# A change to a kernel

A Trainium2 kernel in raw Bass. Each change is traced through the code before it is run; then its result is given, and at the end why.

## The inputs

From the reference program:

~~~python
D_MODEL = 1024
BATCH = 1
SEQ = 512
DEPTH = 2
CHUNK = 64
HEAD_DIM = 64
ROPE_THETA = 10000.0
EPS = 1e-6
NEG_INF = -1e30
A_Q_HEADS = 8
A_KV_HEADS = 2
A_WINDOW = 128
A_WIN_CHUNKS = A_WINDOW // CHUNK
B_HEADS = 8
B_PREV_CHUNKS = 8
B_MAX_REL = 128
C_HEADS = 8
C_V_DIM = 2 * HEAD_DIM
Q_BLOCK = 128
A_Q = A_Q_HEADS * HEAD_DIM
A_KV = A_KV_HEADS * HEAD_DIM
A_W = A_Q
B_W = B_HEADS * HEAD_DIM
EVEN_IN = A_Q + 2 * A_KV + A_W + 4 * B_W
EVEN_MIX = A_W + B_W
C_QK = C_HEADS * 2 * HEAD_DIM
C_W = C_HEADS * C_V_DIM
ODD_IN = 2 * C_QK + 2 * C_W
N_EVEN = (DEPTH + 1) // 2
N_ODD = DEPTH // 2
EVEN_SIZES = (A_Q, A_KV, A_KV, A_W, B_W, B_W, B_W, B_W)
N_A_LAYERS = DEPTH // 2
N_B_LAYERS = DEPTH - N_A_LAYERS
DN_ALPHA = (2 * DEPTH) ** 0.25
DN_BETA = (8 * DEPTH) ** -0.25
SSD_EXPAND = 2
SSD_D_INNER = SSD_EXPAND * D_MODEL
SSD_HEAD_DIM = 64
SSD_N_HEADS = SSD_D_INNER // SSD_HEAD_DIM
SSD_N_GROUPS = 8
SSD_HEADS_PER_GROUP = SSD_N_HEADS // SSD_N_GROUPS
SSD_D_STATE = 128
def setup_inputs(seed=0):
    out = dict(first_inputs(seed))
    for name, value in second_inputs(seed + 1).items():
        if name != "x":
            out[name + "_2"] = value
    return out
def setup_inputs(seed=0):
    import zlib
    import numpy as np
    out = dict(_drawn_inputs(seed))
    spreads = {}
    factors = {'ev_norm': 8.0,
     'ev_a_q_norm': 8.0,
     'ev_a_k_norm': 8.0,
     'ev_a_sinks': 8.0,
     'ev_b_q_norm': 8.0,
     'ev_b_k_norm': 8.0,
     'od_norm': 3.398,
     'od_q_norm': 6.374,
     'od_k_norm': 6.62,
     'od_lambda_k1': 3.255,
     'od_lambda_k2': 5.13,
     'od_subln': 7.354,
     'ssd_conv_b_2': 50.256,
     'ssd_D_2': 27.32,
     'ssd_norm_g_2': 25.755,
     'kv_norm_g_2': 8.0,
     'kv_up_k_2': 2.795,
     'q_norm_g_2': 8.0,
     'ffn_conv_b_2': 6.657}
    for name, (base, spread) in spreads.items():
        noise = np.random.default_rng([zlib.crc32(name.encode()), seed]).standard_normal(out[name].shape)
        drawn = base * np.exp(spread * noise) if base else spread * noise
        out[name] = __import__('jax').numpy.asarray(drawn.astype(out[name].dtype))
    for name, factor in factors.items():
        out[name] = (out[name] * factor).astype(out[name].dtype)
    return out
~~~

## The kernel

This version passes the check below. Parts that the changes do not touch are left out, as marked.

~~~python
import math
from contextlib import ExitStack
from dataclasses import dataclass, field
import concourse.bass as bass
from concourse import mybir
import numpy as np
F32 = mybir.dt.float32
F32R = mybir.dt.float32r
I32 = mybir.dt.int32
ACT = mybir.ActivationFunctionType
ALU = mybir.AluOpType
AX = mybir.AxisListType
# ... lines 13 to 39 left out
def cols(ap, k, n=128):
    return ap[:, k * n:(k + 1) * n]
def blocks(ap, n):
    return ap.rearrange("p (a b) -> p a b", b=n)
STEPS = {
    "pe": ("mm", "mm_half", "mm_tok", "ones", "blk", "score", "flip", "pv", "feat", "va_t", "dt_t", "cumsum",
           "bc_t", "x_t", "cb", "u_mm", "cum_t", "cum_b", "y_mm"),
    "act": ("w_hi", "table", "sq", "ln", "rs", "split_hi", "gate", "va_in", "qsq", "exp", "sink", "flip_a",
            "sub_sq", "lam_e", "conv0", "z_in", "xsilu", "zsilu", "bt", "u_in", "cc_e", "sg_e", "dt_in", "dt_abs",
            "dt_e", "dt_ln", "a_exp", "ct_hi", "sel", "wend_e", "gsq", "gln", "grs", "msq", "ln_out", "ln_hi", "csq",
            "f0", "fsilu", "sine", "lat", "q_in", "v_a", "head_hi", "gate_in", "gate_s"),
    "dve": ("nrm", "split_lo", "v_in", "va_out", "bias_s", "bias_m", "neg_sink", "neg_g", "qk_n", "rope_add",
            "mask", "add_b", "mn", "sink_mn", "flip_d", "sink_x", "sums", "rec", "o_n", "y_g", "res_add", "acc",
            "lam_m", "lam_r", "lam_d", "lam_o", "sub_g", "sub_e", "sub_a", "rec2", "mix_c", "mix_d", "tap", "xs",
# ... lines 54 to 64 left out
LENGTHS = {"mm": 681, "mm_half": 362, "mm_tok": 681, "ones": 857, "blk": 857, "turn0": 2000, "turn1": 2000, "cumsum": 960, "bc_t": 330, "dt_t": 270,
           "cb": 896, "cum_b": 240, "cum_t": 900, "sel": 210, "y_mm": 1750, "w_hi": 1048, "table": 1283, "conv0": 778, "f0": 778, "ln": 680,
           "exp": 0, "lam_e": 204, "sub_sq": 570, "sink": 283, "ln_out": 803, "dt_abs": 309, "dt_e": 309,
           "dt_ln": 309, "a_exp": 213, "wend_e": 311, "bt": 480, "nrm": 747, "qk_n": 750, "tap": 749, "ftap": 749,
           "y_d": 746, "gnrm": 746, "mask": 112, "bias_s": 285, "bias_m": 112, "neg_sink": 101, "neg_g": 101,
           "sink_mn": 159, "sink_x": 159, "sums": 168, "rec": 177, "rec2": 152, "mix_c": 160, "sub_e": 160,
           "sub_a": 160, "lam_m": 216, "lam_r": 220, "lam_d": 160, "lam_o": 154, "sub_g": 142, "xs": 418, "seg": 343,
# ... lines 72 to 77 left out
        self.ap, self.freed, self.idle = ap, [], True
class Use:
    def __init__(self, slot):
        self.slot, self.ap, self.freed, self.ready = slot, slot.ap, slot.freed, []
        slot.freed, slot.idle = [], False
    def release(self, *ends):
        self.slot.freed, self.slot.idle = list(ends), True
class Shared:
    def __init__(self, use):
        self.use, self.ap, self.left, self.ends = use, use.ap, 2, []
    def release(self, *ends):
        self.ends += ends
        self.left -= 1
        if not self.left:
            self.use.release(*self.ends)
# ... lines 93 to 97 left out
def ring(aps, freed=()):
    out = Ring([Slot(a) for a in aps])
    for s in out.slots:
        s.freed = list(freed)
# ... lines 102 to 131 left out
class Plan:
    def __init__(self, mem, T, weights):
# ... lines 134 to 141 left out
        self.ends = {}
# ... lines 143 to 145 left out
        self.at, self.ob = Ring(slots[3:6]), Ring(slots[6:8])
        self.pj3, self.ob3 = Ring(slots[0:3]), Ring(slots[5:8])
        self.tmp, self.long = ring(mem["tmp"]), ring(mem["long"])
# ... lines 149 to 174 left out
    def length(self, kind, o):
# ... lines 176 to 190 left out
        if kind in ("mn", "flip_d", "add_b", "mix_d", "head_lo", "down_lo"):
# ... lines 192 to 201 left out
        self.ends[step] = t + (PE_DEEP if name == "pe" else DMA_DEEP + 750 * (kind[:4] == "w_in") if kind in DMA else 0)
# ... lines 203 to 207 left out
    def start(self, rank, gen, last=False):
        task = Task(rank, gen, last)
        at = next((i for i, t in enumerate(self.tasks) if t.rank > rank), len(self.tasks))
        self.tasks.insert(at, task)
        try:
            self.forward(task)
        except StopIteration:
            self.tasks.remove(task)
    def run(self, *gens):
        for rank, gen in gens:
            self.start(rank, gen)
        while any(not (t.last and gens) for t in self.tasks):
            best, at = None, 0.0
            moved = False
            for task in list(self.tasks):
                while callable(task.step) and task.step():
# ... lines 224 to 247 left out
    def taken(self, ring):
        while not ring.free():
            yield ring.free
        return self.take(ring)
# ... lines 252 to 292 left out
    def weight(self, src):
        n = self.ask(src)
        while self.nsplit <= n:
            yield lambda: self.nsplit > n
        return self.w[n]
    def proj_g(self, x, srcs):
        u = Unit((yield from self.taken(self.pj)))
        k0, total = 0, sum(s.shape[1] for s in srcs)
        for src in srcs:
            w = yield from self.weight(src)
            for k in range(src.shape[1]):
                kk = k0 + k
                while x.t[kk] is None:
# ... lines 306 to 310 left out
    def proj_wide_g(self, x, srcs, banks=None):
# ... lines 312 to 314 left out
        for part in range(len(parts)):
            for i, s in enumerate(srcs):
# ... lines 317 to 319 left out
                for k in range(k0, k0 + s[part].shape[1]):
                    while x.t[k] is None:
# ... lines 322 to 328 left out
        while len(at) < len(srcs) or min(at) < total:
            while due() is None and not more():
# ... lines 331 to 342 left out
    def proj_border_g(self, x, srcs, done):
# ... lines 344 to 350 left out
        while len(us) < len(ns) or any(a != [total, total] for a in at):
            while more():
                us.append(Unit(self.take(banks)))
                at.append([0, 0])
            while due() is None and not more():
# ... lines 356 to 380 left out
    def proj_tok_g(self, x, srcs, us):
        k0, total = 0, sum(s.shape[1] for s in srcs)
        for src in srcs:
            w = yield from self.weight(src)
            n = src.shape[2]
            for k in range(src.shape[1]):
                kk = k0 + k
                while x.t[kk] is None:
# ... lines 389 to 393 left out
    def split_g(self, src, hi, lo, ready, freed, n=512):
# ... lines 395 to 399 left out
    def rms_g(self, bank, summed, srcs, toks, gain, x, freed, i=None):
# ... lines 401 to 403 left out
        l = yield from self.taken(self.tmp)
# ... lines 405 to 407 left out
        vs, ends = [], []
        for k in range(len(srcs) + 2):
            if k < len(srcs):
                v = yield from self.taken(self.tmp)
# ... lines 412 to 420 left out
    def halves_g(self, src, ready, dst, parts, freed=()):
        his, ends = [], []
# ... lines 423 to 426 left out
        dst.ready = ends
# ... lines 428 to 436 left out
        his, twice, ends = [], [], []
# ... lines 438 to 443 left out
        dst.ready = his + twice + ends
# ... lines 445 to 448 left out
    def qk_prep_g(self, u, gain, rope, key, pool, done):
        s = yield from self.taken(self.tmp)
        a = yield ("qsq", s, u)
        st = yield from self.taken(self.aux)
        r = yield from self.taken(self.tmp)
# ... lines 454 to 457 left out
        g = yield from self.taken(self.tmp)
# ... lines 459 to 461 left out
        g.ready = [b]
# ... lines 463 to 467 left out
    def rope_g(self, g):
        x = yield from self.taken(self.tmp)
        dst = yield from self.taken(self.tmp)
# ... lines 471 to 478 left out
        dst.ready = [b3]
        self.rope_used = [b1, b2]
        return dst
    def flip_g(self, blocks, n, ready, pts):
        pt = yield from self.taken(pts)
# ... lines 484 to 486 left out
        pt.ready = [(yield (on, pt, tb, t, 128 * n))]
        tb.release(pt.ready[0])
        return pt, t
class LayerNorm:
    def __init__(self, P, gain, bias, x=None):
        self.P, self.res, self.gain, self.bias, self.x = P, P.mem["res"], gain, bias, x
        self.kept = [[] for _ in range(8)]
        self.tok, self.c, self.after, self.squares, self.acc, self.freed = {}, {}, {}, [], None, None
    def center(self, k):
        P, x = self.P, self.res[:, k, :]
        self.c[k] = yield ("cen", x, self.pivot.ap, self.pivot.ready, self.tok[k], list(self.after.get(k, [])), 512)
        self.p_used.append(self.c[k])
        s = yield from P.taken(P.tmp)
        s.ready = [(yield ("csq", s.ap, s.freed, x, self.c[k], 512))]
        self.after[k] = list(s.ready)
        self.squares.append(s)
        if k == 5:
            self.shift = yield from P.taken(P.tmp)
# ... lines 505 to 520 left out
    def add(self, k, tok):
        P, res = self.P, self.res
        self.tok[k] = tok
        if k == 1:
            self.first = yield from P.taken(P.tmp)
# ... lines 526 to 541 left out
    def whole(self, k0):
        P = self.P
# ... lines 544 to 548 left out
        for k in range(k0, 8):
            self.s.append(Shared((yield from P.taken(P.tmp))))
        self.d = Shared((yield from P.taken(P.tmp)))
        self.pivot_t = self.p_used[:1]
    def half(self, i, toks):
        P, res, cs = self.P, self.res, HALF[i]
        part = lambda b: b.ap[:, cs]
        acc, shift, pivot, d = part(self.acc), part(self.shift), part(self.pivot), part(self.d)
        acc_t, shift_t, c, after = list(self.acc_t), list(self.shift_t), dict(self.c), {}
        used = list(self.p_used)
        for k in range(self.k0, 8):
            while toks[k] is None:
# ... lines 561 to 606 left out
class SquareNorm:
    def __init__(self, P, gain, x):
        self.P, self.res, self.gain, self.x, self.acc, self.freed = P, P.mem["res"], gain, x, None, None
        self.toks = [None] * 8
    def add(self, k, tok):
        P = self.P
        self.toks[k] = tok
        s = yield from P.taken(P.tmp)
        s.ready = [(yield ("sq", s.ap, s.freed, self.res[:, k, :], tok, 512))]
# ... lines 616 to 621 left out
    def whole(self, k0):
        self.k0, self.acc_t, self.acc, self.s = k0, self.acc.ready, Shared(self.acc), []
        for k in range(k0, 8):
            self.s.append(Shared((yield from self.P.taken(self.P.tmp))))
    def half(self, i, toks):
        P, cs = self.P, HALF[i]
        part = lambda b: b.ap[:, cs]
        acc, acc_t, done = part(self.acc), self.acc_t, list(self.toks)
        for k in range(self.k0, 8):
            while toks[k] is None:
# ... lines 632 to 641 left out
class Splits:
    def __init__(self, P, x, freed):
        self.P, self.res, self.x, self.freed = P, P.mem["res"], x, freed
# ... lines 645 to 650 left out
    def half(self, i, toks):
        x, cs = self.x, HALF[i]
        for k in range(self.k0, 8):
            while toks[k] is None:
# ... lines 655 to 657 left out
def outputs(P, y, srcs, evac, norm, third=lambda: [], wide=3, halves=1, begin=None):
# ... lines 659 to 661 left out
    def follow():
        for k in range(k0):
            while toks[k] is None:
# ... lines 665 to 681 left out
        norm.freed = P.fence()
# ... lines 683 to 688 left out
    yield from P.proj_halves_g(y, [srcs(j) for j in range(k0, 8)], lambda i, j, u: P.start(2, post_half(i, j, u)))
    return toks + both
@dataclass
class Tile:
    s: object
    p: object
    mn: object
    sm: object
# ... lines 697 to 699 left out
        self.P, self.sg, self.over = P, sg, over
# ... lines 701 to 719 left out
class Halves:
    def __init__(self, P, n):
        self.P, self.n, self.small = P, n, n <= 256
    def banks(self):
        P, n = self.P, self.n
# ... lines 725 to 727 left out
        else:
            while not P.sb.free(2):
# ... lines 730 to 733 left out
    def probs(self, pr):
# ... lines 735 to 737 left out
        else:
            while not pr.free(2):
# ... lines 740 to 744 left out
def even_layer(P, norm):
# ... lines 746 to 750 left out
        P.zeroed = [P.put("zero", z) for z in (l0[64:128, :], l1[0:64, :])]
# ... lines 752 to 754 left out
    def first_norm(i):
        cs = HALF[i]
        ss = []
        for k in range(8):
            s = yield from P.taken(P.tmp)
# ... lines 760 to 787 left out
    def prep(fb, j, gain, rope, key, pool):
        u = yield from P.proj_g(x, [w[j]])
        while None in gates.t[0:4] or len(tgain) < 2:
# ... lines 791 to 793 left out
    def va_post(u):
        vf = yield from P.taken(P.tmp)
# ... lines 796 to 807 left out
        yield from P.proj_border_g(x, [w[j] for j in range(3)], lambda j, u: P.start(4, gates.first(j, u)))
# ... lines 809 to 829 left out
    def finish(fb, ob, mn, sm, ends):
        if fb < 4:
            sx = yield from P.taken(rl)
            t = yield ("sink_x", sx, mn.ap, negsink(fb), ends + [tneg])
            t = yield ("sink", sx.ap, t)
            t = yield ("sums", sm.ap, sx.ap, [t] + ends)
            sx.release(t)
            ends = ends + [t]
        t = yield ("rec", sm.ap, ends)
        o = yield from P.taken(P.tmp)
        t = yield ("o_n", o, ob, 64, sm.ap, ends + [t])
        mn.release(t)
        sm.release(t)
        f = yield ("feat", ob, o, t)
        o.release(f)
        while gates.t[fb] is None:
            yield lambda: gates.t[fb] is not None
        v = yield from P.taken(P.tmp)
        e = yield ("y_g", v, ob, None, gates.sg[:, fb, :], f, gates.t[fb])
        ob.release(e)
        yt[fb] = yield from P.split_g(v.ap, yH[:, fb, :], yL[:, fb, :], [e], [])
        v.release(yt[fb])
    def back(fb, i, kb0, halves, tiles, ob, mn, sm, ends):
        nb = halves.n // 128
        for hs in ([(0, 1)] if halves.small else [(0,), (1,)]):
            pt, t = yield from P.flip_g([cols(halves.p[hh], b) for hh in hs for b in range(nb)], nb * len(hs),
                                        [tiles[hh].expd for hh in hs], pts)
            if hs[-1]:
                for u in halves.p_uses:
                    u.release(t, *([] if halves.small else [t0]))
            t0 = t
            for at, hh in enumerate(hs):
                vs = [va[:, kb0 + b, hh * 64:hh * 64 + 64] if fb < 4 else
                      vb[:, kb0 + b, (2 * fb - 8 + hh) * 64:(2 * fb - 7 + hh) * 64] for b in range(nb)]
                t = yield ("pv", ob, (2 * i + hh) * 64, 64, [pt.ready, tv],
                           [cols(pt.ap, at * nb + b) for b in range(nb)], vs)
                ends.append(t)
            pt.release(t)
        if len(ends) == 16:
            P.start(2, finish(fb, ob, mn, sm, ends))
    def attend():
        while len(tv) < 5 or len(tb) < 8:
            yield lambda: len(tv) == 5 and len(tb) == 8
        for fb in range(8):
            kb = 0 if fb < 4 else fb
            while "q" not in got.get(fb, ()) or "k" not in got.get(kb, ()):
# ... lines 876 to 878 left out
            mn, sm = (yield from P.taken(rl)), (yield from P.taken(rl))
            ends = []
            for i in range(4):
# ... lines 882 to 893 left out
                if i == 3 and fb == 7:
                    scored.append(t)
                if fb < 4:
                    t = [(yield ("mask", g.s[0:64, :, n - 64:n], t))]
                    if i > 0:
                        t = [(yield ("mask", g.s[64:128, :, 0:64], t))]
                else:
                    w0 = 128 if i == 0 else 256
                    t = [(yield ("add_b", g.s[:, :, n - w0:n], bt[:, 2 * fb - 8:2 * fb - 6, 256 - w0:256], t, tb,
                                 2 * w0))]
                t = yield ("mn", mn.ap[:, 2 * i:2 * i + 2], g.s, t, mn.freed, 2 * n)
                if fb < 4:
                    t = yield ("sink_mn", mn.ap[:, 2 * i:2 * i + 2], negsink(fb), [t, tneg])
                yield from g.probs(pr)
                tiles = []
                for hh in range(2):
                    j = 2 * i + hh
                    e = yield ("exp", g.p[hh], g.s[:, hh, :], mn.ap[:, j:j + 1], sm.ap[:, j:j + 1], t,
                               [g.freed(g.p_uses), sm.freed], n)
                    tiles.append(Tile(g.s, g.p[hh], mn, sm, e))
                    ends.append(e)
                for u in g.uses:
                    u.release(*(a.expd for a in tiles))
                P.start(1, back(fb, i, kb0, g, tiles, ob, mn, sm, ends))
    y = Acts(yH, yL, 8)
    yt = y.t
    evac = lambda j, u, cs: ("res_add", res[:, j, cs], u, cs, [P.xload[0][j], P.xload[1][j]])
    rt, scored = [], []
    third = lambda: P.sb.slots[1:2] if scored else []
    P.run((1, attend()), (2, first_norm(0)), (3, first_norm(1)), (6, bias()), (8, stream()))
    return rt
def odd_layer(P, x, rt, parts, freed, over):
    mem, T = P.mem, P.T
    res, H, L = mem["res"], mem["xh"], mem["xl"]
    yH, yL = mem["yh"], mem["yl"]
    w = T["o_fm"]
    gates = Gates(P, mem["o_sg"], over)
    v = mem["o_v"]
    tv = []
    lam = mem["lam"]
    tl = []
    for j in range(2):
        lq, lk = (mem["lqk"][:, 128 * j + o:128 * j + o + 64] for o in (0, 64))
        t = P.put("lam_m", lq, lk, P.lload)
        t = P.put("lam_r", lam[:, j:j + 1], lq, t)
        tl.append(P.put("lam_e", lam[:, j:j + 1], t))
    t = P.put("lam_d", lam, tl)
    tlam = P.put("lam_o", lam, t)
    tsub = P.put("sub_g", P.V("subln"), P.pload)
    tgain = P.put("neg_g", P.V("od_qn"), P.pload)
    qs, ks, rl, rs, pr, pts = (ring(mem[n], over) for n in ("qz", "kz", "small", "r8", "o_pr", "o_pt"))
    got = {}
    def prep(h, j, gain, key, pool):
        u = yield from P.proj_g(x, [w[j]])
        while None in gates.t[0:4]:
            yield lambda: None not in gates.t[0:4]
        P.start(4, P.qk_prep_g(u, (P.V(gain), tgain), True, key, pool,
                               lambda dst: got.setdefault(h, {}).__setitem__(key, dst)))
        return u
    def v_post(b, half, u):
        t = yield ("v_in", v[:, b, half * 512:(half + 1) * 512], u, over)
        u.bank.release(t)
        tv.append(t)
    def stream():
        yield from P.proj_border_g(x, [w[j] for j in range(3)], lambda j, u: P.start(4, gates.first(j, u)))
        P.start(4, gates.first(3, (yield from P.proj_g(x, [w[3]]))))
        yield from prep(0, 8, "od_qn", "q", qs)
        yield from prep(0, 16, "od_kn", "k", ks)
        for half in range(2):
            us = []
            for r in (P.at, P.at, P.at, P.ob):
                us.append(Unit((yield from P.taken(r))))
            yield from P.proj_tok_g(x, [T["o_v"][half, j] for j in range(4)], us)
            for b in range(4):
                P.start(5, v_post(b, half, us[b]))
        for h in range(1, 8):
            yield from prep(h, 8 + h, "od_qn", "q", qs)
            u = yield from prep(h, 16 + h, "od_kn", "k", ks)
            for j in gates.beside.get(h, ()):
                u = yield from P.proj_g(x, [w[j]])
# ... lines 974 to 989 stand in the diff
        o = yield from P.taken(P.tmp)
        t2 = yield ("o_n", o, ob, 128, rr.ap[:, 4:8], [t, ends, to])
        rr.release(t2)
        f = yield ("feat", ob, o, [t2, ends])
        o.release(f)
        while gates.t[h] is None:
            yield lambda: gates.t[h] is not None
        z = yield from P.taken(P.tmp)
        e = yield ("y_g", z, ob, P.V("subln"), gates.sg[:, h, :], f, [gates.t[h], tsub])
# ... lines 999 to 1014 stand in the diff
        for h in range(8):
            while len(got.get(h, ())) < 2:
                yield lambda: len(got.get(h, ())) == 2
# ... lines 1018 to 1024 stand in the diff
                yield from g.banks()
                t = []
                for a in range(2):
                    t.append((yield ("score", g.s[:, a, :], [(q.ap[a], k.ap[a]), (q.ap[a], k.ap[2 + a])], i, 0,
                                     g.freed(g.uses), [q.ready, k.ready, P.zeroed], n)))
                if i == 3:
                    q.release(*t)
                    k.release(*t)
                if i == 3 and h == 7:
                    scored.append(t)
                t = yield ("mask", g.s[0:64, :, n - 64:n], t)
# ... lines 1036 to 1053 stand in the diff
    scored = []
    third = lambda: P.sb.slots[1:2] if scored else []
    P.run((1, attend()), (8, stream()))
@dataclass
class Group:
    xs: object
    z: object
    x_t: list
    z_t: list
    gate_t: list
def ssd(P, x, norm, over):
    mem, T = P.mem, P.T
    res, H, L = mem["res"], mem["xh"], mem["xl"]
    yH, yL = mem["sy_h"], mem["sy_l"]
    pj2, P.pj = P.pj, P.pj3
    tmps = P.tmp
    spare = tmps.slots[2:]
    P.tmp = Ring(tmps.slots[0:2])
    old = [over] + [s.freed for s in spare]
    dt, dta, cum, wend = (mem["dts"][:, j, :, :] for j in range(4))
    dec = {}
    def steps(u):
        s0, s1 = (yield from P.taken(P.tmp)), (yield from P.taken(P.tmp))
        t = yield ("dt_in", s1, u)
        u.bank.release(t)
        bank = yield from P.taken(P.at)
        t = yield ("dt_t", bank, s1, t)
        t = yield ("dt_b", s0, bank, t)
        bank.release(t)
        a = yield ("dt_abs", s1.ap[:, 0:128], s0.ap[:, 0:128], t)
        a = yield ("dt_e", s1.ap[:, 0:128], -1.0, a)
        a = yield ("dt_ln", s1.ap[:, 0:128], a)
        dec["dt"] = tdt = yield ("dt_o", dt, s0, s1, a, old)
        s0.release(tdt)
        s1.release(tdt)
        a = yield ("a_exp", P.B("alog", 0, 32), P.later)
        dec["dta"] = yield ("dta", dta, dt, a, tdt)
        yield from decay()
    def decay():
        cb = yield from P.taken(P.at)
        t = yield ("cumsum", cb, dta, dec["dta"])
        dec["cum"] = yield ("cum_n", cum, cb, t)
        ctb = yield from P.taken(P.at)
        t = yield ("cum_t", ctb, dta, dec["dta"])
        ct = mem["s_ct"]
        t = yield ("ct_hi", ct[0:32, :], ctb.ap[0:32, :], t, P.rope_used)
        t = yield ("ct_lo", ct[32:64, :], ctb.ap[0:32, :], ct[0:32, :], t)
        ctb.release(t)
        dec["ct"] = [t, (yield ("sel", mem["s_sel"][0:64, :], P.c(C_SEL, 32)[0:64, :], P.rope_used))]
        t2 = yield ("wend_a", wend, cb, cum, dec["cum"])
        cb.release(t2)
        t3 = yield ("wend_e", wend, t2)
        dec["wend"] = yield ("wend_m", wend, dt, t3)
    xr, zr = ring(mem["s_xbc"], old), ring(mem["s_z"], old)
    one = {n: ring([mem[n]], old) for n in ("s_bt", "s_xdt", "s_xw", "s_st", "s_u")}
    one["s_cbm"] = ring([blocks(spare[0].ap, 128)], old)
    seg, ec = ring([s.ap for s in spare[1:4]], old), ring([s.ap for s in spare[4:7]], old)
    got = {}
    normed = []
    def conv(G, j, ch, u):
        v = G.xs.ap[:, j, :]
        t = yield ("conv0", v, u, P.V("cb", ch), P.V("cw", 3 * 32 + ch), G.xs.freed)
        for tap in (2, 1, 0):
            t = yield ("tap", v, u, P.V("cw", tap * 32 + ch), 3 - tap, t)
        u.bank.release(t)
        G.x_t[j] = t
    def z_in(G, j, u):
        G.z_t[j] = yield ("z_in", G.z.ap[:, j, :], u, G.z.freed)
        u.bank.release(G.z_t[j])
    def zsilu(G):
        G.gate_t += [P.put("zsilu", G.z.ap[:, j, :], G.z_t[j]) for j in range(2)]
    def last_gates():
        while 7 not in got or None in got[7].z_t:
            yield lambda: 7 in got and None not in got[7].z_t
        P.put("table", "silu_and_others", [])
        zsilu(got[7])
        P.put("table", "natural_log_exp_and_others", [])
    def scan(g):
        G = got[g]
        xs, X = G.xs, G.xs.ap
        while None in G.x_t or "wend" not in dec or (g and None in got[g - 1].z_t):
# ... lines 1135 to 1174 left out
        y2, ends, yb, pair = [None] * 2, [], [None] * 2, ([], [])
        state = {"heads": 0}
        def head(hh):
# ... lines 1178 to 1190 left out
            s1 = yield ("seg_m", sg, cbm, a2, cbm_t)
            s2 = yield ("cc_m", cc, X, a1, ti, x_t)
            pair[j].append((hh, sg, cc, [xdt_t, s1], [ti, s2]))
            if hh % 2:
                while len(pair[j]) < 2 or state["heads"] < hh - 1:
# ... lines 1196 to 1213 left out
                while len(G.gate_t) < 2:
# ... lines 1215 to 1221 left out
        for hh in range(4):
            while len(normed) < g - 1 or state["heads"] < hh - 2:
                yield lambda: len(normed) >= g - 1 and state["heads"] >= hh - 2
            P.start(1, head(hh))
        while state["heads"] < 4:
            yield lambda: state["heads"] == 4
        if g == 7:
            for s in spare:
                s.freed, s.idle = [state["end"]], True
            P.tmp = tmps
            P.start(7, restore(state["end"]))
    def group_norm(g, y2):
        ss = []
        for j in range(2):
            sq = yield from P.taken(P.tmp)
# ... lines 1237 to 1243 left out
        r = yield from P.taken(P.tmp)
# ... lines 1245 to 1247 left out
        ends = []
# ... lines 1249 to 1258 left out
    def scans():
        for g in range(8):
            while g not in got:
# ... lines 1262 to 1288 left out
    def begin():
        while len(x8) < 8:
            yield lambda: len(x8) == 8
    P.run((1, scans()), (3, last_gates()), (8, stream()))
    P.pj = pj2
def ffn(P, layer, x, kept, norm, over):
# ... lines 1295 to 1298 left out
    pj2, P.pj = P.pj, Ring([P.slots[i] for i in (0, 1, 7, 3)])
    at, halves, gated = y.t, {}, []
    wc = lambda tap, c: P.V("fw", (layer * 3 + tap) * 44 + c)
    def post(c, u):
        j = c % 22
        a = yield from P.taken(P.tmp)
# ... lines 1305 to 1315 left out
        a.ready = [t]
# ... lines 1317 to 1334 left out
        yield from outputs(P, y, down, evac, norm, wide=1)
    evac = lambda j, u, cs: ("res_al", res[:, j, cs], u, cs, [kept[j], x.t[j]])
    P.run((8, stream()))
    P.pj = pj2
def rotation(P):
    ti, tp, tf = (yield from P.taken(P.tmp)), (yield from P.taken(P.tmp)), (yield from P.taken(P.tmp))
# ... lines 1341 to 1365 left out
    P.rope_ready = [t1, t2]
def mla(P, x, kept, norm, over):
# ... lines 1368 to 1375 left out
        dst.ready = [(yield ("lat", dst, u, over))]
        u.bank.release(*dst.ready)
    def latent(us, gain, c, freed):
        bank = yield from P.taken(P.aux)
        for k, u in enumerate(us):
            while not u.ready:
                yield lambda: u.ready
            s = yield from P.taken(P.tmp)
# ... lines 1384 to 1386 left out
        yield from P.rms_g(bank, t, [u.ap for u in us], [u.ready for u in us], lambda k: P.V(gain, k), c, freed)
# ... lines 1388 to 1400 left out
    kr.freed = [over]
# ... lines 1402 to 1404 left out
    def k_turn():
        while not g.ready:
# ... lines 1407 to 1420 left out
        q.ready = [t]
        u.bank.release(t)
        got["q"][h] = q
    def r_post(h, u):
        c = yield from P.taken(P.tmp)
        c.ready = [(yield ("q_in", c, u, -scale))]
# ... lines 1427 to 1461 left out
    def finish(h, ob, mn, sm, to):
        r = yield ("rec", sm.ap[:, 0:4], to)
        o = yield from P.taken(P.tmp)
        t = yield ("o_n", o, ob, 128, sm.ap[:, 0:4], to + [r])
        mn.release(t)
        sm.release(t)
        f = yield ("feat", ob, o, t)
        o.release(f)
        yt[h] = yield from P.split_g(ob.ap, yH[:, h, :], yL[:, h, :], [f], rotdone)
        ob.release(yt[h])
    def back(h, i, p, n, e, ob, mn, sm, to):
        nb = n // 128
        pt, t = yield from P.flip_g([cols(p.ap, b) for b in range(nb)], nb, e, rings["m_pt"])
        p.release(t)
        t = yield ("pv", ob, i * 128, 128, [pt.ready, tv], [cols(pt.ap, b) for b in range(nb)],
                   [v[:, b, h * 128:(h + 1) * 128] for b in range(nb)])
        pt.release(t)
        to.append(t)
        if len(to) == 4:
            P.start(2, finish(h, ob, mn, sm, to))
    def attend():
        for h in range(8):
            while h not in got["q"] or h not in got["k"] or h // 2 not in got["r"] or "kr" not in got or len(tv) < 8:
# ... lines 1485 to 1489 left out
            mn, sm = (yield from P.taken(rings["small"])), (yield from P.taken(rings["small"]))
            to = []
            for i in range(4):
# ... lines 1493 to 1505 left out
                t = yield ("mn", mn.ap[:, i:i + 1], S, t, mn.freed, n)
                p = yield from P.taken(rings["m_p"])
                e = yield ("exp", p.ap[:, 0:n], S, mn.ap[:, i:i + 1], sm.ap[:, i:i + 1], t, [p.freed, sm.freed], n)
                s.release(e)
                P.start(1, back(h, i, p, n, e, ob, mn, sm, to))
# ... lines 1511 to 1518 left out
    P = Plan(mem, T, weights)
    P.pload = [P.put("const_in"), P.put("vec_in")]
    P.xload = ([], [])
# ... lines 1522 to 1529 left out
    P.later = [P.put("bro_in"), P.put("table_in")]
    P.rope_ready = P.later
    P.lload = [P.put("lqk_in")]
    P.bload = [P.put("bias_in"), P.later]
# ... lines 1534 to 1537 left out
    x2, freed = acts(), []
# ... lines 1539 to 1554 left out
        self.e, self.P, self.S, self.seen = e, P, S, {}
# ... lines 1556 to 1567 left out
def pe_program(e, P, S):
    pe = Lane(e, P, S)
    ident, ones = P.c(C_ID), P.c(C_ONE)
    for kind, o in P.steps["pe"]:
        if kind == "mm":
            u, w, k, x, kk, first, last = o
            hi, lo = cols(P.mem["wh"][w.m % NWR], k), cols(P.mem["wl"][w.m % NWR], k)
# ... lines 1575 to 1582 left out
        elif kind == "mm_half":
            u, w, k, x, kk, i, first, last = o
            hi, lo = cols(P.mem["wh"][w.m % NWR], k), cols(P.mem["wl"][w.m % NWR], k)
# ... lines 1586 to 1595 left out
        elif kind == "mm_tok":
            u, w, k, n, x, kk, b, first, last = o
            hi, lo = cols(P.mem["wh"][w.m % NWR], k, n), cols(P.mem["wl"][w.m % NWR], k, n)
# ... lines 1599 to 1613 left out
        elif kind == "blk":
            st, s, squared = o
            pe.freed(st)
            pe.wait_ge(squared)
# ... lines 1618 to 1626 left out
        elif kind == "flip":
# ... lines 1628 to 1630 left out
            for k, part in enumerate(parts):
                t = e.transpose(cols(tb.ap, k), part, ident)
            t.then_inc(S["flip"], 1)
        elif kind == "pv":
# ... lines 1635 to 1637 left out
            for j, (pt, v) in enumerate(zip(pts, vs)):
                t = e.matmul(ob.ap[:, c:c + n], pt, v, start=(j == 0), stop=(j == len(vs) - 1),
                             skip_group_check=True)
            t.then_inc(S["pv"], 1)
        elif kind == "feat":
            fb, ot, normed = o
            pe.wait_ge(normed)
            for i in range(4):
                t = e.transpose(cols(fb.ap, i), cols(ot.ap, i), ident)
            t.then_inc(S["feat"], 1)
        elif kind == "va_t":
# ... lines 1649 to 1651 left out
            for i in range(4):
                t = e.transpose(cols(bank.ap, i), cols(vf.ap, i), ident)
            t.then_inc(S["va_t"], 1)
        elif kind == "dt_t":
            bank, s1, ready = o
            pe.freed(bank)
            pe.wait_ge(ready)
            for i in range(4):
                t = e.transpose(bank.ap[:, i * 32:(i + 1) * 32], s1.ap[0:32, i * 128:(i + 1) * 128],
# ... lines 1661 to 1669 left out
        elif kind == "bc_t":
# ... lines 1671 to 1673 left out
            for c in range(3):
                t = e.transpose(cols(tb.ap, c), cols(X[:, 2, :], c), ident)
            t.then_inc(S["bc_t"], 1)
        elif kind == "x_t":
# ... lines 1678 to 1680 left out
            for c in range(4):
                t = e.transpose(cols(tb.ap, c), cols(X[:, j, :], c), ident)
            t.then_inc(S["x_t"], 1)
        elif kind == "cb":
# ... lines 1685 to 1687 left out
            for c in range(4):
                t = e.matmul(cols(bank.ap, c), cols(X[:, 2, :], c), cols(X[:, 3, :], c), start=True, stop=True,
                             skip_group_check=True)
            t.then_inc(S["cb"], 1)
        elif kind == "u_mm":
# ... lines 1693 to 1696 left out
            for c in range(c0, c0 + nch):
                t = e.matmul(ub.ap[:, (c - c0) * 256:(c - c0 + 1) * 256], cols(bt.ap, c), xw.ap[:, c, :],
# ... lines 1699 to 1713 left out
        elif kind == "y_mm":
# ... lines 1715 to 1718 left out
            for c in range(4):
                for hh, sg, cc, _, _ in heads:
                    out = yb.ap[64 * (hh % 2):64 * (hh % 2) + 64, c * 128:(c + 1) * 128]
                    t = e.matmul(out, xdt.ap[:, c, hh * 64:(hh + 1) * 64], cols(sg.ap, c), start=True, stop=(c == 0),
                                 skip_group_check=True)
                for hh, sg, cc, _, st_ready in heads if c else ():
                    pe.wait_ge(st_ready)
                    out = yb.ap[64 * (hh % 2):64 * (hh % 2) + 64, c * 128:(c + 1) * 128]
                    t = e.matmul(out, st.ap[:, (c - 1) * 256 + hh * 64:(c - 1) * 256 + (hh + 1) * 64], cols(cc.ap, c),
                                 start=False, stop=True, skip_group_check=True)
            t.then_inc(S["y_mm"], 1)
def act_program(e, P, S):
# ... lines 1731 to 1733 left out
    for kind, o in P.steps["act"]:
# ... lines 1735 to 1787 left out
        elif kind == "flip_a":
            pt, tb, flipped, n = o
            act.wait_ge(flipped)
            act.freed(pt)
            e.activation(pt.ap[:, 0:n], tb.ap[:, 0:n], ACT.Copy).then_inc(S["flip_a"], 1)
        elif kind == "sub_sq":
# ... lines 1794 to 1797 left out
            e.activation(junk, src, ACT.Square, accum_out=out).then_inc(S["sub_sq"], 1)
# ... lines 1799 to 1807 left out
        elif kind == "lam_e":
            lam, ready = o
            act.wait_ge(ready)
            e.activation(lam, lam, ACT.Exp).then_inc(S["lam_e"], 1)
# ... lines 1812 to 1849 left out
        elif kind == "dt_in":
            s1, u = o
            act.wait_ge(u.done)
            act.freed(s1)
            e.activation(s1.ap, u.bank.ap, ACT.Copy).then_inc(S["dt_in"], 1)
# ... lines 1855 to 1950 left out
def dve_program(e, P, S):
    dve = Lane(e, P, S)
    for kind, o in P.steps["dve"]:
# ... lines 1954 to 2009 left out
        elif kind == "mn":
# ... lines 2011 to 2013 left out
            e.tensor_reduce(least, s, AX.X, ALU.min).then_inc(S["mn"], 1)
# ... lines 2015 to 2025 left out
        elif kind == "flip_d":
            pt, tb, flipped, n = o
            dve.wait_ge(flipped)
            dve.freed(pt)
            e.tensor_copy(pt.ap[:, 0:n], tb.ap[:, 0:n]).then_inc(S["flip_d"], 1)
# ... lines 2031 to 2058 left out
        elif kind == "acc":
            acc, s, acc_ready, squared, n = o
            dve.wait_ge(acc_ready)
            dve.wait_ge(squared)
# ... lines 2063 to 2071 left out
        elif kind == "lam_d":
            lam, ready = o
            dve.wait_ge(ready)
            e.tensor_tensor(lam[:, 2:3], lam[:, 1:2], lam[:, 0:1], ALU.subtract).then_inc(S["lam_d"], 1)
        elif kind == "lam_o":
            lam, ready = o
            dve.wait_ge(ready)
            e.tensor_scalar(lam[:, 3:4], lam[:, 2:3], -LAMBDA_INIT, None, ALU.add).then_inc(S["lam_o"], 1)
# ... lines 2080 to 2083 left out
        elif kind == "sub_e":
            out, total, eps, ready = o
            dve.wait_ge(ready)
            e.scalar_tensor_tensor(out, total, eps, total, ALU.mult, ALU.mult).then_inc(S["sub_e"], 1)
        elif kind == "sub_a":
            out, squares, ready = o
            dve.wait_ge(ready)
            e.tensor_tensor(out, out, squares, ALU.add).then_inc(S["sub_a"], 1)
        elif kind == "rec2":
            out, total, summed = o
            dve.wait_ge(summed)
            e.reciprocal(out, total).then_inc(S["rec2"], 1)
        elif kind == "mix_c":
            c, total, lam, inverted = o
            dve.wait_ge(inverted)
            e.scalar_tensor_tensor(c, total, c, lam[:, 3:4], ALU.mult, ALU.mult).then_inc(S["mix_c"], 1)
        elif kind == "mix_d":
            p, p2, c, ready, n = o
            dve.wait_ge(ready)
            e.scalar_tensor_tensor(p, p2, c, p, ALU.mult, ALU.add).then_inc(S["mix_d"], 1)
# ... lines 2104 to 2122 left out
        elif kind == "seg":
# ... lines 2124 to 2127 left out
            e.tensor_scalar(cols(sg.ap, c), cols(bank.ap, c), cum, 0.0, ALU.add, ALU.min).then_inc(S["seg"], 1)
# ... lines 2129 to 2180 left out
        elif kind == "dt_o":
            dt, s0, s1, ready, freed = o
            dve.wait_ge(ready)
            dve.wait_ge(freed)
            e.scalar_tensor_tensor(dt.rearrange("p a b -> p (a b)"), s0.ap[:, 0:128], 0.0, s1.ap[:, 0:128], ALU.max,
# ... lines 2186 to 2220 left out
        elif kind == "var":
            d, sq, squared, summed, n = o
            dve.wait_ge(squared)
# ... lines 2224 to 2351 left out
def build(nc, T, out):
    with ExitStack() as ctx:
        sem = lambda n: ctx.enter_context(nc.semaphore(n))
        S = {kind: sem("s_" + kind) for kind in ENGINE if kind != "table"}
# ... lines 2356 to 2392 left out
        mem["lam"] = at("lam", o + 256, [128, 4])
# ... lines 2394 to 2402 left out
        mem["tmp"] = [at(f"tmp{i}", TMP + 2 * K * (i + 2), [128, 512]) for i in range(nt - 2)]
# ... lines 2404 to 2441 left out
        P = order(mem, T, order(mem, T, []).seen)
        P.out = out
# ... lines 2444 to 2552 left out
~~~

## The check

Each version is built for the chip and then run in the instruction-level simulator with its race detector on. The run must end, and the outputs must be finite and agree with the reference within bounds. A version can fail by a data race, a semaphore race, a deadlock, NaN or inf, wrong values, a read of memory that it has not written, or a refusal by the build. The simulator fills memory that was never written with NaN and refuses most reads of bytes that still belong to an earlier tile.

## Change 1, to the kernel above

~~~diff
--- before.py
+++ after.py
@@ -974,16 +974,12 @@
                 P.start(5, gates.bring(j, u))
         freed.append(u.done)
         yield from outputs(P, y, lambda j: [T["o_out"][j]], evac, parts, third)
-    def finish(h, ob, mn, sm, rr, to):
-        ends = []
-        j = yield from P.taken(P.tmp)
-        for i in range(4):
-            ends.append((yield ("sub_sq", cols(j.ap, i), ob.ap[:, i * 128:(i + 1) * 128], rr.ap[:, i:i + 1], to,
-                                rr.freed, j.freed)))
-        j.release(*ends)
+    def finish(h, ob, mn, sm, rr, to, ends):
         s1 = sm.ap.rearrange("p (i a) -> p i a", a=2)[:, :, 0]
-        t = yield ("sub_e", rr.ap[:, 4:8], s1, 128 * 1e-6, ends)
-        t = yield ("sub_a", rr.ap[:, 4:8], rr.ap[:, 0:4], t)
+        t = yield ("sub_e", rr.ap[:, 4:8], s1, 128 * 1e-6, [to, rr.freed])
+        while len(ends) < 4:
+            yield lambda: len(ends) == 4
+        t = yield ("sub_a", rr.ap[:, 4:8], rr.ap[:, 0:4], [t] + ends)
         sm.release(t)
         mn.release(t)
         t, a = yield from P.rstd_g(rr.ap[:, 4:8], rr.ap[:, 4:8], 1.0 / 128, 0.0, t, [])
@@ -999,16 +995,17 @@
         ob.release(e)
         yt[h] = yield from P.split_g(z.ap, yH[:, h, :], yL[:, h, :], [e], over)
         z.release(yt[h])
-    def back(h, i, g, ready, ob, mn, sm, rr, to):
+    def back(h, i, g, ready, ob, mn, sm, rr, to, ends):
         nb = i + 1
         pt, t = yield from P.flip_g([cols(g.p[0], b) for b in range(nb)], nb, ready, pts)
         g.p_uses[0].release(t)
         t = yield ("pv", ob, i * 128, 128, [pt.ready, tv], [cols(pt.ap, b) for b in range(nb)],
                    [v[:, b, h * 128:(h + 1) * 128] for b in range(nb)])
-        pt.release(t)
         to.append(t)
         if len(to) == 4:
-            P.start(2, finish(h, ob, mn, sm, rr, to))
+            P.start(2, finish(h, ob, mn, sm, rr, to, ends))
+        ends.append((yield ("sub_sq", cols(pt.ap, 0), cols(ob.ap, i), rr.ap[:, i:i + 1], t, rr.freed, [])))
+        pt.release(ends[-1])
     def attend():
         while len(tv) < 8:
             yield lambda: len(tv) == 8
@@ -1018,7 +1015,7 @@
             q, k = got[h]["q"], got[h]["k"]
             ob = yield from P.taken(P.ob)
             mn, sm, rr = (yield from P.taken(rl)), (yield from P.taken(rl)), (yield from P.taken(rs))
-            to = []
+            to, squared = [], []
             for i in range(4):
                 n = (i + 1) * 128
                 g = Halves(P, n)
@@ -1036,18 +1033,18 @@
                 t = yield ("mn", mn.ap[:, 2 * i:2 * i + 2], g.s, t, mn.freed, 2 * n)
                 yield from g.probs(pr)
                 ex = []
-                for a in range(2):
+                for a in (1, 0):
                     j = 2 * i + a
                     ex.append((yield ("exp", g.p[a], g.s[:, a, :], mn.ap[:, j:j + 1], sm.ap[:, j:j + 1], t,
                                       [g.freed(g.p_uses), sm.freed], n)))
                 for u in g.uses:
                     u.release(*ex)
-                r = yield ("rec2", mn.ap[:, 2 * i:2 * i + 1], sm.ap[:, 2 * i + 1:2 * i + 2], ex)
-                c = yield ("mix_c", mn.ap[:, 2 * i:2 * i + 1], sm.ap[:, 2 * i:2 * i + 1], lam, [r, tlam])
+                r = yield ("rec2", mn.ap[:, 2 * i:2 * i + 1], sm.ap[:, 2 * i + 1:2 * i + 2], ex[0:1])
+                c = yield ("mix_c", mn.ap[:, 2 * i:2 * i + 1], sm.ap[:, 2 * i:2 * i + 1], lam, [r, tlam] + ex)
                 d = yield ("mix_d", g.p[0], g.p[1], mn.ap[:, 2 * i:2 * i + 1], [c] + ex, n)
                 if not g.small:
                     g.p_uses[1].release(d)
-                P.start(1, back(h, i, g, d, ob, mn, sm, rr, to))
+                P.start(1, back(h, i, g, d, ob, mn, sm, rr, to, squared))
     y = Acts(yH, yL, 8)
     yt = y.t
     evac = lambda j, u, cs: ("res_add", res[:, j, cs], u, cs, rt[j])
~~~

### Trace

1. The hunks in order.
 - `finish`: gains an `ends` argument. Its loop of four `sub_sq` and the `P.tmp` scratch `j` are removed. `sub_e` now waits on `[to, rr.freed]`, and `sub_a` on `[t] + ends` once four are listed.
 - `back`: gains `ends`. After its `pv` it emits one `sub_sq` that reads `cols(ob.ap, i)`, writes junk to `cols(pt.ap, 0)` and accumulates into `rr.ap[:, i:i + 1]`. `pt` is released on that step instead of on `pv`.
 - `attend`, first part: a list `squared` per head.
 - `attend`, second part: the two `exp` run with a = 1 and then a = 0. `rec2` waits on `ex[0:1]`, `mix_c` on `[r, tlam] + ex`, and `squared` goes to `back`.

2. `finish`: does `sub_e` still have its inputs? It reads `s1`, the even columns of `sm`, and writes `rr.ap[:, 4:8]`. The even columns were written by the a = 0 `exp`. `pv` follows `flip_g`, which follows `mix_d`, which waits on `[c] + ex`, so `to` carries those writes. `rr.freed` covers the earlier owner of `rr`. The operands are SBUF tensors on the Vector engine, as before.

3. `sub_a` reads `rr.ap[:, 0:4]`. `finish` starts when `len(to) == 4`, before the last `back` has yielded its `sub_sq`. The line `while len(ends) < 4` holds `finish` until all four tokens are in the shared list, and `[t] + ends` is formed after that. All four accumulator columns are therefore waited for. `o_n` and `feat` take the same `ends`, now the parameter, so the overwrite of `ob` by `feat` comes after every `sub_sq`.

4. `sm` and `mn` are released on `sub_a`. The remaining readers of `mn` are the `mix_d` steps, which precede the `pv` steps in `to`. `sub_a` waits on `sub_e`, which waits on `to`, so that order closes.

5. `back`: is the junk write into `pt` safe? With nb = 1, `pt` holds columns 0 to 127, and with nb = 4 columns 0 to 511. The junk takes columns 0 to 127 in both cases. Its token is `t`, the `pv` that read `pt`, so the matmul reads are finished. `pt.release(ends[-1])` makes the next flip wait for the junk write. The empty list in place of `j.freed` therefore loses nothing. The declared dtype of `o_pt` is in left-out lines.

6. Does the `sub_sq` read of `ob` meet a PE write? Block i is 128 columns of one 512-column `ob`. The old code waited on all of `to` before any read. The new one waits only on its own `pv`. For i = 0, `sub_sq` reads columns 0 to 127 while the `pv` of i = 1 may write columns 128 to 255 of the same bank and partitions. That `pv` waits on `[pt.ready, tv]`, and nothing in it names an earlier `sub_sq`. The Trainium skill's PSUM page says that TensorE writing and ScalarE reading one bank and quadrant at once collide, even at disjoint columns. Nothing printed orders these two, so this is a possible bank conflict, depending on timing. Whether the simulator counts disjoint columns is not shown.

7. The `start=(j == 0)` of the `pv` for i = 1 clears written-bits over the bank. Does that harm block 0? The PSUM page says only bits are cleared and the data stays. Block 0's accumulation is complete by then, so its values survive.

8. `attend`: now the reversed `exp` pair. For i = 0, `mn` writes columns 0 and 1 of `mn`. The first `exp` has a = 1 and j = 1: bias `mn[:, 1]`, sum into `sm[:, 1]`. The second has a = 0 and j = 0: bias `mn[:, 0]`, sum into `sm[:, 0]`. So `ex[0]` is the token of a = 1 and `ex[1]` that of a = 0.

9. `rec2` reads `sm.ap[:, 2 * i + 1:2 * i + 2]`, which is column 1, written by `ex[0]`. The read side of the narrower wait is right. What does it write? Its output is `mn.ap[:, 2 * i:2 * i + 1]`, which is column 0. Column 0 is the bias operand of the a = 0 `exp`, the one behind `ex[1]`.

10. Does anything hold `rec2` until that bias has been read? The program shows `dve.wait_ge(summed)` and then `e.reciprocal(out, total)`, with `summed` equal to `ex[0:1]`. That is the only wait of the step. Tokens of `exp` are in ACT queue order, and the a = 1 token is the earlier one. When it is reached, the a = 0 `exp` is just starting on ACT, over n elements per partition, and `rec2` may write column 0 on the Vector engine meanwhile. The architecture page says engines run in parallel and are ordered only through semaphores. So the write and the bias read are unordered.

11. Could an earlier Vector instruction carry the order? The step before `rec2` in this generator is `mn`, which precedes both `exp`. Other tasks may interleave Vector steps, but none is required to wait for this a = 0 `exp`. For i = 3 the same holds: `rec2` writes column 6 while the `exp` of a = 0 reads column 6 at n = 512, a longer read. Every one of 8 heads × 4 blocks has this pattern. The old code passed the whole of `ex`, which contained the second token and closed it.

12. `mix_c` reads `sm[:, 2i]` and `mn[:, 2i]` and waits on `[r, tlam] + ex`. That is complete, but it comes after `rec2`, so it does not protect the bias. `mix_d` waits on `[c] + ex`, and `g.uses` are released on both `exp` tokens. These close.

13. Weighing. The overwrite of `mn[:, 2i]` by `rec2` against the bias read of the a = 0 `exp` is missing an order in every block and head, starting with the first block of the odd layer. A race detector should flag it however the timing falls. The `ob` bank overlap in step 6 is a second candidate of the same kind, but depends on timing and is met later. If the reciprocal landed early the softmax numbers would be wrong too, yet the unordered access comes first. The forecast is a data race.

Verdict before the run: it fails with a data race (chance of passing: 4 in 100).

### Result

The version failed with a data race.

~~~text
RaceCondition: Single-core race (core 0)
WRITE(small0_69) without proper synchronization with prior op READ(small0_69) which is Activation instruction #316, but this WRITE is only synchronized with Activation instructions through #315.
Prior Instruction I-11521 : ACT Activation out=[dt.float32@o_pr0_106_set:[[512, 128], [1, 128]], dt.float32@small1_70_set:[[8, 128], [1, 1]]] in=[dt.float32@ps_set+1536:[[4096, 128], [1, 128]], dt.float32@small0_69_set:[[8, 128], [1, 1]], -1, 0] func=ActivationFunctionType.Exp  update:S[s_exp]++1
Current Instruction I-14778 : DVE Reciprocal wait:S[s_exp]>=65 out=[dt.float32@small0_69_set:[[8, 128], [1, 1]]] in=[dt.float32@small1_70_set+1:[[8, 128], [1, 1]]]  update:S[s_rec2]++1
~~~

## Trying a fix

Steps 9 to 11 found it: the Reciprocal waits for `s_exp` 65, through Activation #315, and writes `small0_69` column 0, which Activation #316 (I-11521) still reads as bias. The finished a = 1 `exp` leaves column `2 * i + 1` free, so the reciprocal belongs there.

~~~diff
--- before.py
+++ after.py
@@ -1040,7 +1040,7 @@
                 for u in g.uses:
                     u.release(*ex)
-                r = yield ("rec2", mn.ap[:, 2 * i:2 * i + 1], sm.ap[:, 2 * i + 1:2 * i + 2], ex[0:1])
-                c = yield ("mix_c", mn.ap[:, 2 * i:2 * i + 1], sm.ap[:, 2 * i:2 * i + 1], lam, [r, tlam] + ex)
-                d = yield ("mix_d", g.p[0], g.p[1], mn.ap[:, 2 * i:2 * i + 1], [c] + ex, n)
+                r = yield ("rec2", mn.ap[:, 2 * i + 1:2 * i + 2], sm.ap[:, 2 * i + 1:2 * i + 2], ex[0:1])
+                c = yield ("mix_c", mn.ap[:, 2 * i + 1:2 * i + 2], sm.ap[:, 2 * i:2 * i + 1], lam, [r, tlam] + ex)
+                d = yield ("mix_d", g.p[0], g.p[1], mn.ap[:, 2 * i + 1:2 * i + 2], [c] + ex, n)
                 if not g.small:
                     g.p_uses[1].release(d)
~~~

`rec2` now overwrites only the bias whose reader, `ex[0]`, it waits for; `mix_c` and `mix_d` follow the value to that column, with unchanged arithmetic and waits. No slot or step is added. The remaining risk is step 6: `sub_sq` may read one block of `ob` while the next `pv` writes another block of that bank. The columns are disjoint, so a byte-wise detector should accept it, and a pass is likelier than not. Chance of passing: 77 in 100.

The patched version failed with a data race.

~~~text
PsumBankConflict: PSUM bank conflict (core 0): PE WRITE(ps) and the earlier Activation READ(ps) both use PSUM bank 6, partitions 0-31, and nothing orders them: the earlier instruction is Activation instruction #407 and engine PE is only synchronized with Activation instructions through #406. Two engines may not access one 2048-byte PSUM bank within the same 32-partition quadrant at the same time, reads included and whether or not their bytes overlap (here partitions 0-127 on Activation and 0-127 on PE): the bank is one single-ported RAM per partition and the hardware does not arbitrate. On trn2 the NEFF runs to completion and NRT reports TRAINIUM_NC_ERROR_TYPE_PSUM_COLLISION (NRT_EXEC_COMPLETED_WITH_ERR, code 1004), a colliding read can return corrupted data and a colliding Activation or DVE write is mostly dropped; measured for every pairing of a PE write, an Activation read or write and a DVE read or write in one block, clean across quadrants and across banks. Order the two with a semaphore wait, or put them on different banks. (neuron-cc's scheduler fences such pairs, in a pass co
~~~

### A second try, on top of the first

The first fault is gone: `small0_69` is no longer named, and a second fault that it hid now shows, the one step 6 foresaw. The message, cut at "in a pass co", has PE write bank 6 after Activation #407 read it, with PE synchronized only through #406. The reader is likely a `sub_sq` on `ob`: `back` emits it after its own `pv`, while the next block's `pv` waits on `[pt.ready, tv]` alone. Blocks i and i + 1 share bank and partitions, so disjoint columns do not help; moving `sub_sq` into `back` set this off. A repair has to order both ways. Each `pv` must follow the previous block's `sub_sq` in emission, so no later `pv` slips ahead of that read, and must wait on its token.

~~~diff
--- before.py
+++ after.py
@@ -1000,5 +1000,7 @@
         pt, t = yield from P.flip_g([cols(g.p[0], b) for b in range(nb)], nb, ready, pts)
         g.p_uses[0].release(t)
-        t = yield ("pv", ob, i * 128, 128, [pt.ready, tv], [cols(pt.ap, b) for b in range(nb)],
+        while len(ends) < i:
+            yield lambda: len(ends) >= i
+        t = yield ("pv", ob, i * 128, 128, [pt.ready, tv, list(ends)], [cols(pt.ap, b) for b in range(nb)],
                    [v[:, b, h * 128:(h + 1) * 128] for b in range(nb)])
         to.append(t)
~~~

Before `pv` i the shared list holds exactly i tokens, so PE waits for every earlier read of that `ob`; `list(ends)` keeps later tokens out, so no cycle forms. `sub_sq` i follows its own `pv`, and `feat` already waits on all four. The new risk is a block that holds `pt` while it waits; earlier blocks start first and ask first, so they likely hold theirs already. A further hidden conflict remains possible, but a pass is likelier. Chance of passing: 84 in 100.

The patched version passed the check.

The pass confirms the two repairs together; a chip did not run them. The patch cures the bank conflict and keeps the reversed `exp` pair and per-block squares, but each later `pv` of a head now waits for the previous `sub_sq`; the overlap that this removes was the conflict itself. "A byte-wise detector should accept it" took the detector to be byte-wise throughout, which is false: between two engines in PSUM it goes by bank and quadrant. "Has to order both ways" overstates: reads behind all of `to` would do. Naming `sub_sq` rested partly on left-out lines.

## Why change 1 failed

Two rules decide the case. A step's waits, or an order already in place, have to cover every pending reader and writer of the bytes that it overwrites, as well as the producers of what it reads. Before the change `rec2` waited on the whole of `ex`, which covered both bias reads. The Trainium skill's architecture page gives the ground: engines run in parallel and only semaphores order them, so a chip could overwrite a bias still being read. Whether it does depends on timing; not run.

The second rule is that of the skill's PSUM page: two engines must be ordered by bank and quadrant, even where their columns are disjoint. Before the change each `sub_sq` waited on all of `to`, so no `pv` of that head could still write the `ob` being read.

The trace in hindsight. The forecast was right about the first failure: steps 9 and 10 decide it and hold, and step 13 rightly placed it first.

Step 6's suspicion proved real. The bank conflict appeared once the first race was mended, and the patched version passed with each `pv` ordered behind the earlier `sub_sq` steps. Step 6 called it dependent on timing and left open whether disjoint columns count; the check counts them, and reports the missing order itself. Step 5's dtype of `o_pt` remains in left-out lines, but the check accepted the junk write.

To carry over. When a wait is narrowed from several producers to one, check not only the bytes read but also the bytes written: every pending reader or writer of the destination, such as an activation that reads its bias column, must still be ordered before the write, by the remaining wait or by an order already in place. When a read of PSUM moves earlier, check its bank, in every quadrant that it touches, for accesses of other engines that may now run beside it.
